# A change to a kernel

A Trainium2 kernel in raw Bass. Each change is traced through the code before it is run; then its result is given, and at the end why.

## The inputs

From the reference program:

~~~python
D_MODEL = 1024
BATCH = 1
SEQ = 512
DEPTH = 2
N_CONV_LAYERS = DEPTH // 2
N_ATTN_LAYERS = DEPTH - N_CONV_LAYERS
CONV_WIDTH = 3
HEAD_DIM = 64
N_HEADS = D_MODEL // HEAD_DIM
BRANCHES = ((128, 1), (512, 4), (2048, 16))
N_BRANCHES = len(BRANCHES)
Q_WIDTH = N_BRANCHES * N_HEADS * HEAD_DIM
D_FF = -(-8 * D_MODEL // (3 * 256)) * 256
ROPE_THETA = 10000.0
RMS_EPS = 1e-6
NEG_INF = -1e30
DEPTH_2 = 1
D_MIX = D_MODEL
N_Q_HEADS = 8
N_KV_HEADS = 2
Q_PER_KV = N_Q_HEADS // N_KV_HEADS
D_ATTN = N_Q_HEADS * HEAD_DIM
D_CONV = D_MIX - D_ATTN
CONV_WIDTH_2 = 31
WINDOW = 128
BLOCK = 128
N_BUCKETS = 32
MAX_EXACT = N_BUCKETS // 2
MAX_DISTANCE = 128
D_FF_2 = int(math.ceil(8 * D_MODEL / 3 / 256) * 256)
EPS = 1e-6
D_Q = N_Q_HEADS * HEAD_DIM
D_KV = N_KV_HEADS * HEAD_DIM
D_IN = D_Q + 2 * D_KV + 2 * D_CONV
_drawn_inputs = setup_inputs
def setup_inputs(seed=0):
    out = dict(first_inputs(seed))
    for name, value in second_inputs(seed + 1).items():
        if name != "x":
            out[name + "_2"] = value
    return out
def setup_inputs(seed=0):
    import zlib
    import numpy as np
    out = dict(_drawn_inputs(seed))
    spreads = {}
    factors = {'ffn_post_g_2': 3.055, 'conv_dw_b_2': 3.68, 'conv_ln_b_2': 7.568, 'attn_sinks_2': 8.0}
    for name, (base, spread) in spreads.items():
        noise = np.random.default_rng([zlib.crc32(name.encode()), seed]).standard_normal(out[name].shape)
        drawn = base * np.exp(spread * noise) if base else spread * noise
        out[name] = __import__('jax').numpy.asarray(drawn.astype(out[name].dtype))
    for name, factor in factors.items():
        out[name] = (out[name] * factor).astype(out[name].dtype)
    return out
~~~

## The kernel

This version passes the check below. Parts that the changes do not touch are left out, as marked.

~~~python
import itertools
import math
from contextlib import ExitStack
import numpy as np
import concourse.bass as bass
from concourse import mybir
F32 = mybir.dt.float32
F32R = mybir.dt.float32r
BF16 = mybir.dt.bfloat16
I32 = mybir.dt.int32
ACT = mybir.ActivationFunctionType
ALU = mybir.AluOpType
AX = mybir.AxisListType
P = 128
S = 512
# ... lines 16 to 18 left out
FC = D_FF // P
HD = 64
# ... lines 21 to 27 left out
PE_BLOCK = CB - 1
# ... lines 29 to 32 left out
GROUP = 9
# ... lines 34 to 36 left out
PIECES = [(0, 1), (1, 2), (2, 4), (4, 6), (6, 8)]
# ... lines 38 to 42 left out
QKV = DOWN_A + FC // 2
# ... lines 44 to 54 left out
EV_GROUP = 8
EV_CONV, EV_FFN_A = 0, 12
EV_QKV = EV_FFN_A + FC
# ... lines 58 to 67 left out
CDB = CDW + TAPS2 * CB
LNG = CDB + CB
# ... lines 70 to 72 left out
POST_GAIN = [None, G_MIX_POST, G_FFN_POST, G_MIX_POST + KC, G_FFN_POST + KC, G2_MIX_POST, G2_FFN_POST]
LAST_ROWS = [None, FFN_A - 1, QKV - 1, FFN_B - 1, IN2 - 1, FFN_C - 1, UNITS - 1]
KEPT = [(), (1, 2, 3), (1, 2, 3), (), (1, 2, 3), ()]
# ... lines 76 to 87 left out
HALVES = [slice(0, S // 2), slice(S // 2, S)]
PLAIN = 4
Q = S
QB11, QT1, QT3, QT2, QB22, QB21, QT4 = range(7)
RAW_OF = {QB11: 0, QT4: 1, QB22: 2, QB21: 3}
# ... lines 93 to 115 left out
class SelfOrder:
    def __init__(self, eng, sem):
        self.eng, self.sem, self.n, self.i, self.per = eng, sem, 0, None, 0
    def mark(self, ins):
        ins.then_inc(self.sem, 1)
        self.n += 1
# ... lines 122 to 124 left out
    def wait(self, back=0):
        self.eng.wait_ge(self.sem, self.value(back))
    def link(self, ins):
        self.mark(ins)
        self.wait()
    def enter(self, i, per):
        self.i, self.per, self.start = i, per, self.n
    def leave(self, turns):
        assert self.n - self.start == self.per, (self.n - self.start, self.per)
        self.i = None
# ... lines 135 to 143 stand in the diff
def interleaved(units, chunks):
    done = 0
    for n, (pair, names) in enumerate(GROUP_STEPS):
        for name in names:
            yield "step", pair, name
        upto = units * chunks * (n + 1) // len(GROUP_STEPS)
# ... lines 150 to 167 left out
def program(nc, x_t, pos, w_all, par, par2, masks, ident_c, zr_c, rel, onehot, skew, h_save, out_t):
    ctx = ExitStack()
    with ctx:
        cursor = [-(-nc.sbuf_base // 32) * 32]
        def sb(name, shape, dt=F32, at=None):
            size = int(np.prod(shape[1:])) * (2 if dt == BF16 else 4)
            if at is None:
                at = cursor[0]
                cursor[0] += -(-size // 32) * 32
            assert at + size <= nc.sbuf_usable_end, (name, at + size)
            return nc.alloc_sbuf_tensor_at(name, shape, dt, offset=at)
        def sem(name):
            return ctx.enter_context(nc.semaphore(name))
# ... lines 181 to 217 left out
        tail = region + 3 * K16
        u1 = sb("u1", [P, 2, S + 2], at=tail)
        cg = sb("cg", [P, 2, S], at=tail + 4160)
        cv = sb("cv", [P, 2, S], at=tail + 4160 + 4096)
        o_t = sb("o_t", [P, KC, S], at=region)
        qk = sb("qk", [P, 12, S], at=tail)
# ... lines 224 to 230 stand in the diff
        v2 = sb("v2", [P, 4, P], at=tail + 8192 + 2048)
        u2_at = tail + 8192 + 4096
        u2 = sb("u2", [P, CB, S + 32], at=u2_at)
        c2_at = u2_at + CB * (S + 32) * 4
        c2 = sb("c2", [P, CB, S], at=c2_at)
        bias2 = sb("bias2", [P, 8, 256], at=c2_at + CB * S * 4)
        par2_s = sb("par2_s", [P, P2COLS], at=c2_at + CB * S * 4 + 8192)
        sq = sb("sq", [P, KC, S], at=region + K16)
        work_at = cursor[0]
# ... lines 240 to 242 left out
        sin_t = sb("sin_t", [P, S])
        par_s = sb("par_s", [P, PCOLS])
        mask_b = sb("mask_b", [P, 3 * P], BF16)
        ident = sb("ident", [P, P])
        ident_b = sb("ident_b", [P, P], BF16)
        zr = sb("zr", [P, P + 3])
# ... lines 249 to 255 stand in the diff
        pt = sb("pt", [P, 2, 256], at=5 * S * 4 + work_at)
# ... lines 257 to 266 stand in the diff
        PADDED = TAPS2 - 1 + S
        u_hi = sb("u_hi", [P, PADDED], F32R, at=region + K16 + 4 * S * 4)
        u_lo = sb("u_lo", [P, PADDED], F32R, at=region + 2 * K16 + 4 * S * 4)
        rel_s = sb("rel_s", [P, 8], at=region)
        onehot_s = sb("onehot_s", [P, 384], at=region + 64)
        erow = sb("erow", [P, 384], at=region + 2048)
# ... lines 273 to 276 left out
        bank = [ctx.enter_context(nc.psum_tensor(f"bank{i}", [P, S], F32)) for i in range(8)]
# ... lines 278 to 281 left out
        evac = sem("evac")
# ... lines 283 to 346 left out
        at_exp = sem("at_exp")
        at_perm = sem("at_perm")
        at_diff = sem("at_diff")
        at_c0 = sem("at_c0")
        at_cm = sem("at_cm")
        at_scaled = sem("at_scaled")
# ... lines 353 to 359 stand in the diff
        b_row = sem("b_row")
        b_rowcopied = sem("b_rowcopied")
        b_scores = sem("b_scores")
        b_logits = sem("b_logits")
        b_negmax = sem("b_negmax")
# ... lines 365 to 396 left out
        dve_order = sem("dve_order")
        block = ctx.enter_context(nc.Block())
        PRE_GAIN = [G_MIX_PRE, G_FFN_PRE, None, G_FFN_PRE + KC, G2_MIX_PRE, G2_FFN_PRE]
        def parts_of(u):
            if not QKV <= u < ATT_OUT:
                return [(slice(0, UNIT), None)]
            lam = (u - QKV) % GROUP
            col = G_MIX_PRE + KC if lam < 6 and lam % 2 == 0 else G_KV
            if lam < 7:
                return [(slice(256 * k, 256 * k + 256), gain(col + k)) for k in range(KC)]
            half = KC // 2
            return [(slice(512 * k, 512 * k + 512), gain(col + half * (lam - 7) + k)) for k in range(half)]
# ... lines 409 to 423 left out
        def _(sp):
            for n in range(len(PIECES)):
# ... lines 426 to 428 left out
                if n >= 2:
                    first, last = PIECES[n]
                    sp.dma_start(h[:, first:last, :], x_t[first:last].rearrange("m p s -> p m s")).then_inc(first_x[n], 16)
            sp.dma_start(ident[:], ident_c).then_inc(tables_loaded, 16)
            sp.dma_start(zr[:], zr_c).then_inc(tables_loaded, 16)
            sp.dma_start(mask_f[:], masks).then_inc(tables_loaded, 16)
            sp.dma_start(pos_i[:], pos.to_broadcast([P, S])).then_inc(tables_loaded, 16)
# ... lines 436 to 441 left out
            for n, (hf, first, last) in enumerate(END_PARTS):
                sp.wait_ge(end_ready, n + 1)
                sp.dma_start(out_t[first:last, :, HALVES[hf]].rearrange("m p s -> p m s"),
                             h[:, first:last, HALVES[hf]]).then_inc(out_written, 16)
            sp.wait_ge(out_written, 16 * len(END_PARTS))
        @block.gpsimd
        def _(pool):
# ... lines 449 to 451 left out
            for n in range(8):
                pool.wait_ge(unit_done, CONV_IN + 4 + n)
                pool.dma_start(skew[n:n + 1], erow[n:n + 1, :].unsqueeze(1).to_broadcast([1, P, 384])).then_inc(skew_written, 16)
# ... lines 455 to 462 left out
        def _(act):
# ... lines 464 to 476 left out
            def round_parts(u, parts, last):
                for part, g in parts:
                    ins = nc.scalar.activation(w_hi[slot(u)][:, part], w_raw[u % 2][:, part], ACT.Copy,
                                               scale=1.0 if g is None else g)
# ... lines 481 to 490 left out
            def post_norm(t):
                for i, m in enumerate(Y_ORDER[t]):
# ... lines 493 to 500 left out
                    if t == 3:
                        dst = y_sq[:, i, :]
                    else:
                        dst = work[:, ACC if i == 0 else 1 + i % 2, :]
# ... lines 505 to 517 left out
            def pre_norm_hi(t, m, c=slice(0, S)):
                scale = 1.0 if PRE_GAIN[t] is None else gain(PRE_GAIN[t] + m)
# ... lines 520 to 545 left out
            def ffn(fi, t, u0, ev):
# ... lines 547 to 549 left out
                def forms():
                    act.wait_ge(unit_done, u0 + 2)
                    for n, (src, dst) in enumerate(((1, FS2), (2, FS3), (0, FS1), (3, FS4))):
                        act.wait_ge(x_formed, 4 * fi + (2, 3, 3, 4)[n])
                        nc.scalar.activation(form_hi[dst][:], x_sum[src][:], ACT.Copy,
                                             scale=-1.0 if dst == FS2 else 1.0).then_inc(form_rounded, 1)
                def round_quarter(l, q, i=None):
                    p, f = (u0 + l) % 2, l % 2
                    src = w_sum[f][:, quarter(q)] if q in (QT1, QT3, QT2) else w_raw[p][:, quarter(RAW_OF[q])]
# ... lines 559 to 606 left out
                for pair in range(2):
                    act.wait_ge(evac, ev + 2 * pair + 1)
# ... lines 609 to 638 left out
            def ff_round(fi, c):
                act.wait_ge(ff_made, 11 * fi + c + 1)
                nc.scalar.activation(ring_hi[ring_of(c)][:].rearrange("p a s -> p (a s)"), ff[:, c, :],
                                     ACT.Copy).then_inc(ffhi_done, 1)
# ... lines 643 to 655 left out
            for n, (first, last) in enumerate(PIECES[:2]):
                act.dma_start(h[:, first:last, :],
                              x_t[first:last].rearrange("m p s -> p m s")).then_inc(first_x[n], 16)
# ... lines 659 to 664 left out
            for n, (first, last) in enumerate(PIECES):
                act.wait_ge(first_landed[n], 16 if n == 0 else 32)
                for p in range(2):
# ... lines 668 to 672 left out
                    ins = nc.scalar.activation(w_hi[p][:, piece(n)], w_raw[p][:, piece(n)], ACT.Copy)
# ... lines 674 to 679 left out
                for m in range(first, last):
# ... lines 681 to 684 left out
            for l in range(12):
                if l == 5:
                    for n, dst in enumerate((sin_t, cos_t)):
                        act.wait_ge(angle_ready, n + 1)
                        nc.scalar.activation(dst[:], (work[:, 4, :], work[:, 5, :])[n], ACT.Sin).then_inc(trig_done, 1)
                    nc.scalar.preload_act_table_set("natural_log_exp_and_others")
                if l % 3 == 2:
                    for m in range(2):
                        b = 2 * (l // 3) + m
                        act.wait_ge(mixf_ready, b + 1)
                        nc.scalar.activation(mix_hi[:, b, :], cg[:, m, :], ACT.Copy).then_inc(mixhi_done, 1)
# ... lines 696 to 708 left out
            def attend(group, pair, name):
                def cnt(per, n):
                    return pair_count(group, pair, per, n)
                if name[0] == "S":
                    for it, a in itertools.product(SCORED[name], range(2)):
                        act.wait_ge(at_negmax, cnt(16, 2 * it + a + 1))
# ... lines 715 to 733 stand in the diff
                    for j in range(4):
                        at = 64 * (j % 2) + 32 * half
                        act.dma_start(qk[at:at + 32, j // 2::2, :],
                                      qk_next[32 * j:32 * j + 32, half::2, :]).then_inc(qk_moved, 16)
            for lam in range(2, GROUP - 2):
                round_unit(QKV + lam + 2)
# ... lines 740 to 751 left out
            def mix_hi_block(b):
                act.wait_ge(at_out, 2 * b + 3)
                nc.scalar.activation(mix_hi[:, b, :], o_t[:, b, :], ACT.Copy).then_inc(mixhi_done, 1)
# ... lines 755 to 759 left out
            for n, (pair, names) in enumerate(GROUP_STEPS):
                for name in names:
                    attend(3, pair, name)
# ... lines 763 to 769 left out
                if fill and fill[0] == 0 and fill[2]:
# ... lines 771 to 775 left out
                    nc.scalar.activation(part[:, m, :], bank[2 + m % 2][:], ACT.Copy).then_inc(fill_saved, 1)
# ... lines 777 to 789 left out
            for l in range(7):
                if l in (1, 3):
                    for m in range(2):
                        act.wait_ge(evac, EV_IN2 + l + 1)
# ... lines 794 to 796 left out
                if l == 4:
                    act.wait_ge(gated, 1)
                    nc.scalar.activation(u_hi[:], u2[:, PE_BLOCK, 0:PADDED],
                                         ACT.Copy).then_inc(uhi_done, 1)
                    nc.scalar.preload_act_table_set("natural_log_exp_and_others")
            def exponentials(t):
# ... lines 803 to 805 left out
                for hh in range(8):
                    nc.scalar.activation(x[:, hh, lo:256], x[:, hh, lo:256], ACT.Exp, scale=-1.0,
                                         bias=nm2s[t % 2][:, hh:hh + 1],
                                         accum_out=l2s[t % 2][:, hh:hh + 1]).then_inc(b_exp, 1)
                nc.scalar.activation(es2s[t % 2], es2s[t % 2], ACT.Exp).then_inc(b_exp, 1)
            def tile_hi(t):
                act.wait_ge(b_av, t + 1)
                nc.scalar.activation(mix_hi[:, 0:4, t * P:(t + 1) * P],
                                     bank[6][:].rearrange("p (b c) -> p b c", b=4),
                                     ACT.Copy).then_inc(mixhi_done, 1)
            act.wait_ge(v_turned, 1)
            nc.scalar.activation(v2[:].rearrange("p t c -> p (t c)"), bank[4][:], ACT.Copy).then_inc(v2_ready, 1)
            exponentials(0)
            for t in range(4):
# ... lines 820 to 822 left out
                for hh in range(DVE_HEADS[t], 8):
                    act.wait_ge(b_exp, 9 * t + hh + 1)
                    nc.scalar.activation(x[:, hh, lo:256], x[:, hh, lo:256], ACT.Copy,
                                         scale=rl2[:, hh:hh + 1]).then_inc(b_prob, 1)
                if t:
                    act.wait_ge(b_av, t)
                for n in range(4):
# ... lines 830 to 834 left out
                    elif n == 2 and t == 3:
                        act.wait_ge(unit_done, DIAG2 + 2)
                        nc.scalar.activation(c2[:, PE_BLOCK, :], bank[7][:], ACT.Identity,
                                             bias=par2_s[:, CDB + PE_BLOCK:CDB + PE_BLOCK + 1]).then_inc(pe_conv_taken, 1)
                    if n % 2 == 0:
                        act.wait_ge(b_trans, 2 * t + n // 2 + 1)
                    dst = pt2[:, n, :].rearrange("p (h k) -> p h k", h=2)[:, :, lo:256]
                    nc.scalar.activation(dst, bank[4 + n % 2][:].rearrange("p (h k) -> p h k", h=2)[:, :, lo:256],
                                         ACT.Copy).then_inc(b_ptcopy, 1)
# ... lines 844 to 861 left out
            for b in range(CB):
                act.wait_ge(ln_scaled, b + 1)
                nc.scalar.activation(c2[:, b, :], c2[:, b, :], ACT.Silu, bias=par2_s[:, LNB + b:LNB + b + 1],
                                     scale=par2_s[:, LNG + b:LNG + b + 1]).then_inc(z_done, 1)
# ... lines 866 to 882 left out
            def end_square(hf, m):
                act.wait_ge(end_done, 7 * hf + m + 1)
                if m == 0:
                    dst, src = work[:, ACC, :], bank[0][:]
                else:
# ... lines 888 to 892 left out
                    dst, src = work[:, row, HALVES[half]], bank[m][:, HALVES[hf]]
                nc.scalar.activation(dst, src, ACT.Square).then_inc(end_sq, 1)
            def end_copy(hf, m):
                c = slice(0, S) if m == 0 else HALVES[hf]
                nc.scalar.activation(y[:, m, c], bank[m][:, c], ACT.Copy,
                                     scale=gain(POST_GAIN[6] + m)).then_inc(end_copied, 1)
# ... lines 899 to 914 left out
        def _(dve):
# ... lines 916 to 969 left out
            def post_norm(t):
# ... lines 971 to 975 left out
                def weights_rest(i):
                    if t < 5 and i in pieces:
# ... lines 978 to 980 left out
                        first, last = pieces[i]
# ... lines 982 to 1016 left out
            def residual(t, m, c=slice(0, S)):
                src = bank[m][:, c] if m in KEPT[t] else y[:, m, c]
# ... lines 1019 to 1045 left out
            def ffn(fi, t, u0, ev):
# ... lines 1047 to 1098 left out
                def split_quarters(l, step, i=None):
# ... lines 1100 to 1109 left out
                    src = (raw[:, quarter(0)], w_sum[f][:, cols], raw[:, 2 * Q:4 * Q], raw[:, quarter(RAW_OF[QT4])])[step]
                    v.tensor_tensor(f_lo[f][:, cols], src, f_hi[f][:, cols].bitcast(F32),
                                    ALU.subtract).then_inc(w_split if step == 3 else q_split, 1)
                def out_crossed(l, i=None):
                    n, at = l - PLAIN, 4 * (l % 2)
                    first, mixed, side, crossed = kept[l % 2]
# ... lines 1116 to 1223 left out
            v.tensor_scalar(erow[0:8, :], bank[2][0:8, 0:384], HD ** 0.5, None, ALU.mult).then_inc(b_rowcopied, 1)
# ... lines 1225 to 1227 left out
            v.tensor_copy(ident_b[:], ident[:]).then_inc(casts_ready, 1)
            def rotary_angles():
                order.link(v.tensor_copy(work[:, 3, :], pos_i[:]))
                order.link(v.tensor_scalar(ang[:], work[:, 3, :], gain(INV_FREQ), None, ALU.mult))
                for n in range(2):
                    r = work[:, 4 + n, :]
                    order.link(v.tensor_scalar(turn[:], ang[:], 1.0 / (2 * math.pi), 0.25 * n, ALU.mult, ALU.add))
                    src = ang[:]
                    for part in (TWO_PI_1, TWO_PI_2, TWO_PI_3):
                        order.link(v.scalar_tensor_tensor(r, turn[:], -part, src, ALU.mult, ALU.add))
                        src = r
# ... lines 1239 to 1242 left out
            for l in range(12):
# ... lines 1244 to 1248 left out
                if l % 3 == 0:
                    if l == 0:
                        order.link(v.tensor_tensor(work[:, 2, :], r_pre[:], r_pre[:], ALU.mult))
                    for m in range(2):
                        ins = scaled(work[:, m, :], b[m][:], work[:, 2, :])
                        if m:
                            ins.then_inc(evac, 1)
                        else:
                            order.mark(ins)
                elif l % 3 == 1:
                    dve.wait_ge(evac, l)
                    for m in range(2):
                        ins = scaled(u1[:, m, 2:S + 2], b[m][:], work[:, m, :])
                        if m:
                            ins.then_inc(evac, 1)
                        else:
                            order.mark(ins)
                    dve.wait_ge(evac, l + 1)
                    order.wait()
                    for tap in range(TAPS1):
                        for m in range(2):
                            w = gain(CONVW + tap * KC + 2 * g3 + m)
                            src = u1[:, m, tap:tap + S]
# ... lines 1272 to 1277 left out
                else:
                    if g3:
                        dve.wait_ge(mixhi_done, 2 * g3)
                    for m in range(2):
                        ins = scaled(cg[:, m, :], b[m][:])
                        if m:
                            ins.then_inc(evac, 1)
                        else:
                            order.mark(ins)
                    order.wait()
                    dve.wait_ge(evac, l + 1)
                    for m in range(2):
                        v.tensor_tensor(cg[:, m, :], cg[:, m, :], cv[:, m, :], ALU.mult).then_inc(mixf_ready, 1)
# ... lines 1291 to 1306 left out
            v.tensor_tensor(cos_t[:], cos_t[:], r_pre[:], ALU.mult)
            order.mark(v.tensor_tensor(sin_t[:], sin_t[:], r_pre[:], ALU.mult))
            order.wait()
            v.memset(cm, 0.0).then_inc(at_out, 1)
            def rotate_first(lam, b, group):
                f = 1.0 if lam % 2 else HD ** -0.5
                if group or lam:
                    dve.wait_ge(rope_done, 6 * group + lam)
                v.scalar_tensor_tensor(turned[:, 0, :], b[0][:], f, cos_t[:], ALU.mult, ALU.mult)
                return v.scalar_tensor_tensor(turned[:, 3, :], b[0][:], f, sin_t[:], ALU.mult, ALU.mult)
            def rotate_second(lam, b, group):
                br, is_k = lam // 2, lam % 2
                f = 1.0 if is_k else HD ** -0.5
                dst = [qk_next[:, 4 * br + 2 * is_k + n, :] for n in range(2)]
                if br:
                    dst = [d.rearrange("p (r n) -> p n r", r=4) for d in dst]
                def seen(slot):
                    t_ = turned[:, slot, :]
                    return t_.rearrange("p (n r) -> p n r", r=4) if br else t_
                v.scalar_tensor_tensor(turned[:, 1, :], b[1][:], f, sin_t[:], ALU.mult, ALU.mult)
                v.scalar_tensor_tensor(turned[:, 2, :], b[1][:], f, cos_t[:], ALU.mult, ALU.mult).then_inc(evac, 1)
                dve.wait_ge(evac, EV_QKV + EV_GROUP * group + lam + 1)
# ... lines 1329 to 1337 stand in the diff
                    ins = take_v(0, t, V0_BANKS[t // 2][:, (t % 2) * 256:(t % 2) * 256 + 256])
                ins.then_inc(evac, 1)
            def take_v12(t):
                for br in (1, 2):
                    ins = take_v(br, t, V12_BANKS[t][:, (br - 1) * 256:br * 256])
                ins.then_inc(evac if t == 3 else v12_taken, 1)
            def take_v12_banks(group):
                for t in range(3):
                    dve.wait_ge(v12_bank, 3 * group + t + 1)
                    take_v12(t)
            def attend(group, pair, name):
                def cnt(per, n):
                    return pair_count(group, pair, per, n)
                if name[0] == "S":
                    if name == "S0":
                        dve.wait_ge(at_out, cnt(2, 1))
                    for it, a in itertools.product(SCORED[name], range(2)):
# ... lines 1355 to 1357 left out
                        dve.wait_ge(at_scores, cnt(8, 2 * (it // 2) + a + 1))
                        if it >= 6:
                            dve.wait_ge(at_trans, cnt(16, 2 * (it - 6) + a + 1))
                        v.tensor_tensor_reduce(p_slot(it, a)[:, lo:256], scores_of(it, a, lo),
                                               mask_b[:, m0:m0 + 256 - lo], -1.0,
                                               -NEG if it < 4 else nm0r[:, n:n + 1], ALU.add, ALU.min,
                                               (nm0 if it < 4 else nm)[:, n:n + 1]).then_inc(at_negmax, 1)
                    if pair == 0 and name == "S1":
                        take_v12(3)
                    if name == "S7":
# ... lines 1368 to 1374 stand in the diff
                    k = ITEM_ORDER[it]
                    lo = P if it == 0 else 0
                    for a in range(2):
                        dve.wait_ge(at_trans, cnt(16, 2 * k + a + 1))
                        if k:
                            dve.wait_ge(at_av, cnt(16, 2 * (k - 1) + a + 1))
                        if it < 4:
                            c = (256 - lo) // P
                            src = bank[4 + a][:, lo:256].rearrange("p (c i r) -> p c r i", c=c, r=4)
                            dst = pt[:, a, lo:256].rearrange("p (c r i) -> p c r i", c=c, r=4)
                            if c == 1:
                                v.tensor_copy(dst[:, 0], src[:, 0]).then_inc(at_ptcopy, 1)
                            else:
                                v.tensor_copy(dst, src).then_inc(at_ptcopy, 1)
                        else:
                            v.tensor_copy(pt[:, a, :], bank[4 + a][:, 0:256]).then_inc(at_ptcopy, 1)
                elif name == "FACTOR":
                    dve.wait_ge(at_c0, cnt(1, 1))
                    for j in range(4):
                        rows = slice(32 * j, 32 * j + 32)
                        dst = cm[rows, :].rearrange("p (r j a) -> p r j a", r=4, j=4)[:, :, j, :]
# ... lines 1396 to 1402 stand in the diff
                        for a in range(2):
# ... lines 1404 to 1418 stand in the diff
                if lam < 6:
                    rotate_first(lam, banks_of(lam), 0)
                    rotate_second(lam, banks_of(lam), 0)
                elif lam == 6:
                    v.tensor_copy(r_col[:], bank[2][:, 0:8]).then_inc(rcol_ready, 1)
# ... lines 1424 to 1432 stand in the diff
                    rest_unit(QKV + GROUP)
            for g in range(1, 4):
                u0 = QKV + GROUP * g
                if g > 1:
                    rest_unit(u0)
# ... lines 1438 to 1444 left out
                for kind, x, step in interleaved(6, 16):
                    if kind == "step":
                        attend(g - 1, x, step)
                        if (x, step) == (1, "S0"):
# ... lines 1449 to 1461 left out
            def mix_lo_block(b):
                dve.wait_ge(mixhi_done, KC + b + 1)
                v.tensor_tensor(mix_lo[:, b, :], o_t[:, b, :], mix_hi[:, b, :].bitcast(F32),
# ... lines 1465 to 1470 left out
            for n, (pair, names) in enumerate(GROUP_STEPS):
                if n == 31:
                    dve.wait_ge(at_av, 16 * KC)
                    dve.wait_ge(w_rounded, FFN_B + 2)
                    rest_parts(FFN_B + 1, quarters(FFN_B + 1)[0:2], False)
                for name in names:
                    attend(3, pair, name)
# ... lines 1478 to 1497 left out
                if FILL_B <= n < FILL_B + KC and n != 25:
                    for m in (5, 6) if n == 26 else (n - FILL_B,):
# ... lines 1500 to 1504 left out
                        v.tensor_tensor(part[:, m, :], part[:, m, :], bank[2 + m % 2][:],
                                        ALU.add).then_inc(fill_added, 1)
# ... lines 1507 to 1519 left out
            first = [(tap, 0) for tap in range(10, TAPS2)]
# ... lines 1521 to 1529 left out
            def conv_taps(n):
                for tap, b in [taps.pop(0) for _ in range(min(n, len(taps)))]:
                    w = par2_s[:, CDW + tap * CB + b:CDW + tap * CB + b + 1]
                    src = u2[:, b, tap:tap + S]
# ... lines 1534 to 1539 left out
            def conv_signal():
                order.wait()
                v.tensor_copy(st[:, 64:65], st[:, 0:1]).then_inc(conv_ready, 1)
# ... lines 1543 to 1671 left out
            def end_scale(hf, q):
                rows, c = end_rows(hf, q)
# ... lines 1674 to 1695 left out
        def _(pe):
            mm = nc.tensor.matmul
# ... lines 1698 to 1854 left out
            def rows(u, c, hi, lo, start=False, i=None, per=2, taken={}, banks=range(KC), base=None):
# ... lines 1856 to 1987 left out
            def attend(group, pair, name):
                def cnt(per, n):
                    return pair_count(group, pair, per, n)
                if name[0] == "S":
                    first = int(name[1])
                    if first % 2:
                        return
                    for a in range(2):
                        if first:
                            pe.wait_ge(at_negmax, cnt(16, 2 * (first - 1) + a + 1))
                    parts = []
                    for it in (first, first + 1):
                        t = it % 4
                        keys = slice((t - 1) * P if t else 0, (t + 1) * P)
                        if it < 4:
                            parts.append((t, 0, keys, P if it == 0 else 0))
                        else:
                            parts += [(t, br, slice(t * P, (t + 1) * P), (br - 1) * P) for br in (1, 2)]
                    for n, (t, br, keys, lo) in enumerate(parts):
                        for a in range(2):
                            rows_ = slice(HD * a, HD * a + HD)
                            at = 256 * (t % 2) + lo
                            ins = mm(bank[a][:, at:at + keys.stop - keys.start], qk[rows_, 4 * br + pair, t * P:(t + 1) * P],
                                     qk[rows_, 4 * br + 2 + pair, keys], start=True, stop=True)
                            if n == len(parts) - 1:
                                ins.then_inc(at_scores, 1)
                elif name[0] == "T":
                    it = int(name[1])
                    k = ITEM_ORDER[it]
                    for a in range(2):
                        if it < 4:
                            pe.wait_ge(at_scaled, cnt(8, 2 * it + a + 1))
                        else:
                            pe.wait_ge(at_exp, cnt(16, 2 * it + a + 1))
                        src = p_slot(it, a)
                        if k:
                            pe.wait_ge(at_ptcopy, cnt(16, 2 * (k - 1) + a + 1))
                        elif pair == 0:
                            pe.wait_ge(v12_taken, 3 * group + 2)
                        for c in range(1 if it == 0 else 0, 2):
                            ins = nc.tensor.transpose(bank[4 + a][:, c * P:(c + 1) * P],
                                                      src[:, c * P:(c + 1) * P], ident[:])
                        ins.then_inc(at_trans, 1)
                elif name[0] == "V":
                    it = int(name[1])
                    k = ITEM_ORDER[it]
                    t = it % 4
                    if k == 0:
# ... lines 2036 to 2056 stand in the diff
                    pe.wait_ge(at_negmax, cnt(16, 8))
                    for r in range(4):
                        for j in range(4):
# ... lines 2060 to 2065 stand in the diff
                        ins = mm(bank[5][:, 0:8], zr[:, 3 - r:3 - r + P], cm[:, 8 * r:8 * r + 8],
                                 start=r == 0, stop=r == 3)
                    ins.then_inc(at_perm, 1)
            for lam in range(2, 6):
                if lam == 3:
                    pe.wait_ge(xr_ready, 3)
                unit(QKV + lam, lam, EV_QKV)
            pe.wait_ge(evac, EV_QKV + 4)
            for n in range(8):
                cols = slice(n, S, 4) if n < 4 else slice((n - 4) * P, (n - 3) * P)
                ins = mm(bank[2][:, n:n + 1], r_pre[0:1, cols], ones[0:1, 0:1], start=True, stop=True)
            ins.then_inc(rcol_ps, 1)
            v0_unit(QKV + 6)
            pe.wait_ge(evac, EV_QKV + 6)
            v12_unit(QKV + 7, 0)
            v12_unit(QKV + 8, 1)
            for g in range(1, 4):
                u0 = QKV + GROUP * g
                pe.wait_ge(evac, EV_QKV + EV_GROUP * g - 1)
                pe.wait_ge(qk_moved, MOVE * g)
                for kind, x, step in interleaved(6, 16):
                    if kind == "step":
                        attend(g - 1, x, step)
                    elif kind == "chunk":
# ... lines 2090 to 2093 left out
                        elif step == KC and x:
                            pe.wait_ge(evac, EV_QKV + EV_GROUP * g + x)
# ... lines 2096 to 2102 left out
                pe.wait_ge(at_ptcopy, 32 * g)
                pe.wait_ge(at_out, 1 + 4 * g)
                v12_unit(u0 + 7, 0)
                v12_unit(u0 + 8, 1)
            def fill_bank(stage, m, half):
                if stage == 0:
# ... lines 2109 to 2114 left out
                    first = half
                else:
# ... lines 2117 to 2122 left out
                    first = 2
# ... lines 2124 to 2128 left out
            pe.wait_ge(evac, EV_QKV + 4 * EV_GROUP - 1)
# ... lines 2130 to 2148 left out
            for m in range(2, KC):
                if m == 2:
                    pe.wait_ge(fill_added, KC)
                elif m == 4:
                    pe.wait_ge(at_ptcopy, 16 * KC)
                elif m == 6:
                    pe.wait_ge(at_out, 2 * KC + 1)
# ... lines 2156 to 2165 left out
            pe.wait_ge(evac, EV_IN2 + 6)
# ... lines 2167 to 2176 left out
            def scores2(t):
# ... lines 2178 to 2180 left out
                for b in range(4):
                    for kv in range(2):
                        rows_ = slice(HD * kv, HD * kv + HD)
# ... lines 2184 to 2326 left out
        for br in range(3):
# ... lines 2328 to 2355 left out
def constants():
# ... lines 2357 to 2362 left out
    ident = np.eye(P, dtype=np.float32)
# ... lines 2364 to 2373 left out
    return masks, ident, zr, onehot, np.tile(inv_freq, 4)[:, None]
def kernel(**inputs):
# ... lines 2376 to 2378 left out
    masks, ident, zr, onehot, inv_freq = constants()
# ... lines 2380 to 2408 left out
~~~

## The check

Each version is built for the chip and then run in the instruction-level simulator with its race detector on. The run must end, and the outputs must be finite and agree with the reference within bounds. A version can fail by a data race, a semaphore race, a deadlock, NaN or inf, wrong values, a read of memory that it has not written, or a refusal by the build. The simulator fills memory that was never written with NaN and refuses most reads of bytes that still belong to an earlier tile.

## Change 1, to the kernel above

~~~diff
--- before.py
+++ after.py
@@ -135,9 +135,9 @@
         self.n = self.start + self.per * turns
 def run(i, per, v):
     return v if i is None else per * i + v
-PAIR_STEPS = (["S0"], ["S1"], ["S2"], ["S3"], ["MAXPERM", "S4"], ["T4", "S5"], ["V4", "T5", "S6"],
-              ["V5", "T6", "S7"], ["V6", "T7", "FACTOR"], ["V7", "FACTORPERM"], ["T0"], ["V0", "T1"],
-              ["V1", "T2"], ["V2", "T3"], ["V3"], ["OUT"])
+PAIR_STEPS = (["S0"], ["S1"], ["S2"], ["S3"], ["MAXPERM", "S4"], ["LPERM", "T4", "S5"], ["V4", "T5", "S6"],
+              ["V5", "T6", "S7"], ["V6", "T7", "FACTOR"], ["V7", "FACTORPERM"], ["T0", "LSUM"], ["V0", "T1", "LWIDE"],
+              ["V1", "T2"], ["V2", "T3", "LTURN"], ["V3", "LROW"], ["OUT"])
 SCORED = {"S0": (0, 1), "S1": (), "S2": (2, 3), "S3": (), "S4": (4, 5), "S5": (), "S6": (6,), "S7": (7,)}
 ITEM_ORDER = {4: 0, 5: 1, 6: 2, 7: 3, 0: 4, 1: 5, 2: 6, 3: 7}
 GROUP_STEPS = [(pair, names) for pair in range(2) for names in PAIR_STEPS]
@@ -224,7 +224,9 @@
         qk_next = sb("qk_next", [P, 12, S], at=region + K16)
         turned = sb("turned", [P, 4, S], at=region + K16 + 12 * S * 4)
         v_at = tail + 12 * S * 4
-        v1s = [sb(f"v1s{b}", [P, 4, 2, 3 * HD], at=v_at + b * 4 * 2 * 3 * HD * 4) for b in range(3)]
+        v1s = [sb(f"v1s{b}", [P, 4, 2, P], at=v_at + b * 4 * 2 * P * 4) for b in range(3)]
+        l_wide = sb("l_wide", [P, 8, HD], at=v_at + 3 * 4 * 2 * P * 4)
+        l_row = sb("l_row", [P, S], at=v_at + 3 * 4 * 2 * P * 4 + S * 4)
         p2s = [sb(f"p2s{n}", [P, 8, 256], at=region + 8192 * n) for n in range(2)]
         q2 = sb("q2", [P, 4, S], at=tail)
         k2 = sb("k2", [P, S], at=tail + 8192)
@@ -249,7 +251,7 @@
         ones = sb("ones", [P, P])
         eps_t = sb("eps_t", [P, 1])
         r_col = sb("r_col", [P, 8])
-        st = sb("st", [P, 96])
+        st = sb("st", [P, 112])
         ACC, TMP, RQ = 0, 3, 5
         p0 = sb("p0", [P, 2, 4, 256], at=work_at)
         pq = sb("pq", [P, 2, 256], at=4 * S * 4 + work_at)
@@ -257,10 +259,10 @@
         r_pre_p = r_pre[:].rearrange("p (a k) -> p a k", a=2)
         def p_slot(it, a):
             return p0[:, a, it, :] if it < 4 else pq[:, a, :] if it % 2 == 0 else r_pre_p[:, a, :]
-        ln_l = sb("ln_l", [P, 2, S], at=work_at)
         pt2 = sb("pt2", [P, 4, S], at=work_at)
         nm0, nm0r, nm, c0, c0n, cm, cdiff = (st[:, 0:8], st[:, 8:16], st[:, 16:24], st[:, 24:32],
                                       st[:, 32:40], st[:, 40:72], st[:, 72:80])
+        l0, l_dil, l_all, l_inv = st[:, 80:88], st[:, 88:96], st[:, 96:104], st[:, 104:112]
         nm2s, l2s, es2s = [[st[:, at + 8 * n:at + 8 * n + 8] for n in range(2)] for at in (0, 16, 32)]
         nsink, rl2 = st[:, 48:56], st[:, 56:64]
         ln_squares = p2s[0]
@@ -353,7 +355,10 @@
         at_trans = sem("at_trans")
         at_ptcopy = sem("at_ptcopy")
         at_av = sem("at_av")
-        at_rl = sem("at_rl")
+        at_lsum = sem("at_lsum")
+        at_lwide = sem("at_lwide")
+        at_lturn = sem("at_lturn")
+        at_lrow = sem("at_lrow")
         at_out = sem("at_out")
         v12_bank = sem("v12_bank")
         v12_taken = sem("v12_taken")
@@ -715,19 +720,17 @@
                         part = p_slot(it, a)[:, P if it == 0 else 0:256]
                         n = 2 * (it % 4) + a
                         nc.scalar.activation(part, part, ACT.Exp, scale=-1.0,
-                                             bias=(nm0 if it < 4 else nm)[:, n:n + 1]).then_inc(at_exp, 1)
+                                             bias=(nm0 if it < 4 else nm)[:, n:n + 1],
+                                             accum_out=(l0 if it < 4 else l_dil)[:, n:n + 1]).then_inc(at_exp, 1)
                 elif name == "FACTOR":
                     act.wait_ge(at_diff, cnt(1, 1))
                     nc.scalar.activation(c0, cdiff, ACT.Exp).then_inc(at_c0, 1)
-                elif name == "V3":
-                    for a in range(2):
-                        act.wait_ge(at_av, cnt(16, 15 + a))
-                        l_rows = slice(HD, P) if a == 0 else slice(0, HD)
-                        o_rows = slice(0, HD) if a == 0 else slice(HD, P)
-                        nc.scalar.activation(ln_l[o_rows, a, :], bank[6 + a][l_rows, :], ACT.Ln).then_inc(at_rl, 1)
-                        act.wait_ge(at_rl, cnt(4, 2 * a + 1))
-                        nc.scalar.activation(ln_l[o_rows, a, :], ln_l[o_rows, a, :], ACT.Exp,
-                                             scale=-1.0).then_inc(at_rl, 1)
+                elif name == "LWIDE":
+                    act.wait_ge(at_lsum, cnt(1, 1))
+                    nc.scalar.activation(l_wide[:], l_inv.unsqueeze(2).to_broadcast([P, 8, HD]), ACT.Copy).then_inc(at_lwide, 1)
+                elif name == "LROW":
+                    act.wait_ge(at_lturn, cnt(1, 1))
+                    nc.scalar.activation(l_row[:], bank[7][:], ACT.Copy).then_inc(at_lrow, 1)
             def move_qk(group):
                 act.wait_ge(rope_done, 6 * group + 6)
                 for half in range(2):
@@ -1329,9 +1332,9 @@
                 v.tensor_tensor(dst[0], seen(0), seen(1), ALU.subtract)
                 v.tensor_tensor(dst[1], seen(2), seen(3), ALU.add).then_inc(rope_done, 1)
             def take_v(br, t, src):
-                src = src.rearrange("p (a c d) -> p a c d", a=2, c=2)
+                src = src.rearrange("p (a d) -> p a d", a=2)
                 col = r_col[:, (4 if br == 0 else 0) + t:(4 if br == 0 else 0) + t + 1]
-                dst = v1s[br][:, t, :, :].rearrange("p a (c d) -> p a c d", c=3)[:, :, 0:3:2, :]
+                dst = v1s[br][:, t, :, :]
                 return v.tensor_scalar(dst, src, col, None, ALU.mult)
             def take_v0():
                 for t in range(4):
@@ -1368,7 +1371,7 @@
                         dve.wait_ge(at_negmax, cnt(16, 16))
                         v.tensor_tensor(cdiff, nm, nm0r, ALU.subtract).then_inc(at_diff, 1)
                 elif name == "MAXPERM":
-                    dve.wait_ge(at_perm, cnt(2, 1))
+                    dve.wait_ge(at_perm, cnt(3, 1))
                     order.link(v.tensor_copy(nm0r, bank[4][:, 0:8]))
                 elif name[0] == "T":
                     it = int(name[1])
@@ -1396,7 +1399,7 @@
                         ins = v.tensor_copy(dst, c0[rows, :].rearrange("p (r a) -> p r a", r=4))
                     ins.then_inc(at_cm, 1)
                 elif name == "FACTORPERM":
-                    dve.wait_ge(at_perm, cnt(2, 2))
+                    dve.wait_ge(at_perm, cnt(3, 3))
                     order.link(v.tensor_copy(c0n, bank[5][:, 0:8]))
                     for t in range(4):
                         lo = P if t == 0 else 0
@@ -1404,15 +1407,18 @@
                             dve.wait_ge(at_exp, cnt(16, 2 * t + a + 1))
                             v.tensor_scalar(p0[:, a, t, lo:256], p0[:, a, t, lo:256],
                                             c0n[:, 2 * t + a:2 * t + a + 1], None, ALU.mult).then_inc(at_scaled, 1)
+                elif name == "LSUM":
+                    dve.wait_ge(at_perm, cnt(3, 2))
+                    order.link(v.tensor_tensor(l_all, bank[4][:, 256:264], c0, ALU.mult))
+                    dve.wait_ge(at_exp, cnt(16, 16))
+                    order.link(v.tensor_tensor(l_all, l_all, l_dil, ALU.add))
+                    v.reciprocal(l_inv, l_all).then_inc(at_lsum, 1)
                 elif name == "OUT":
-                    for a in range(2):
-                        dve.wait_ge(at_rl, cnt(4, 2 * a + 2))
-                        rows = slice(0, HD) if a == 0 else slice(HD, P)
-                        blk = 2 * group + pair
-                        dst = o_t[rows, blk, :].rearrange("p (n r) -> p r n", r=4)
-                        v.tensor_tensor(dst, bank[6 + a][rows, :].rearrange("p (r n) -> p r n", r=4),
-                                        ln_l[rows, a, :].rearrange("p (r n) -> p r n", r=4),
-                                        ALU.mult).then_inc(at_out, 1)
+                    dve.wait_ge(at_lrow, cnt(1, 1))
+                    dve.wait_ge(at_av, cnt(16, 16))
+                    dst = o_t[:, 2 * group + pair, :].rearrange("p (n r) -> p r n", r=4)
+                    v.tensor_tensor(dst, bank[6][:].rearrange("p (r n) -> p r n", r=4),
+                                    l_row[:].rearrange("p (r n) -> p r n", r=4), ALU.mult).then_inc(at_out, 2)
             for lam in range(GROUP):
                 if lam < 7:
                     dve.wait_ge(unit_done, QKV + lam + 1)
@@ -1424,9 +1430,6 @@
                     dve.wait_ge(rcol_ready, 1)
                     order.wait()
                     take_v0()
-                if lam == 3:
-                    for b in range(3):
-                        order.mark(v.memset(v1s[b][:, :, :, HD:2 * HD], 1.0))
                 if 2 <= lam <= GROUP - 3:
                     rest_unit(QKV + lam + 2)
                 if lam == 7:
@@ -2036,21 +2039,25 @@
                         pe.wait_ge(at_out, cnt(2, 1))
                         if pair == 0:
                             pe.wait_ge(evac, EV_QKV + EV_GROUP * (group + 1))
-                    for a in range(2):
-                        pe.wait_ge(at_ptcopy, cnt(16, 2 * k + a + 1))
-                        for c in range(1 if it == 0 else 0, 2):
-                            br = 0 if it < 4 else 1 + c
-                            tile = t - 1 + c if it < 4 else t
-                            vv = v1s[br][:, tile, pair, a * HD:a * HD + P]
+                    first = 1 if it == 0 else 0
+                    for c in range(first, 2):
+                        br = 0 if it < 4 else 1 + c
+                        tile = t - 1 + c if it < 4 else t
+                        for a in range(2):
+                            if c == first:
+                                pe.wait_ge(at_ptcopy, cnt(16, 2 * k + a + 1))
+                            rows_ = slice(HD * a, HD * a + HD)
+                            vv = v1s[br][:, tile, pair, rows_]
                             rhs = pt[:, a, c * P:(c + 1) * P]
                             if it < 4:
-                                out = bank[6 + a][:].rearrange("p (r n) -> p r n", r=4)[:, :, 32 * t:32 * t + 32]
+                                out = bank[6][rows_, :].rearrange("p (r n) -> p r n", r=4)[:, :, 32 * t:32 * t + 32]
                                 rhs = rhs.rearrange("p (r i) -> p r i", r=4)
                             else:
-                                out = bank[6 + a][:, t * P:(t + 1) * P]
+                                out = bank[6][rows_, t * P:(t + 1) * P]
                             ins = mm(out, vv, rhs, start=k == 0 and c == 0, stop=k == 7 and c == 1,
                                      skip_group_check=True)
-                        ins.then_inc(at_av, 1)
+                            if c == 1:
+                                ins.then_inc(at_av, 1)
                 elif name == "MAXPERM":
                     if pair == 0:
                         pe.wait_ge(v12_taken, 3 * group + 1)
@@ -2060,6 +2067,19 @@
                             ins = mm(bank[4][32 * j:32 * j + 32, 2 * r:2 * r + 2], ident[:, r::4],
                                      nm0[:, 2 * j:2 * j + 2], start=True, stop=True)
                     ins.then_inc(at_perm, 1)
+                elif name == "LPERM":
+                    pe.wait_ge(at_exp, cnt(16, 8))
+                    for r in range(4):
+                        for j in range(4):
+                            ins = mm(bank[4][32 * j:32 * j + 32, 256 + 2 * r:258 + 2 * r], ident[:, r::4],
+                                     l0[:, 2 * j:2 * j + 2], start=True, stop=True)
+                    ins.then_inc(at_perm, 1)
+                elif name == "LTURN":
+                    pe.wait_ge(at_lwide, cnt(1, 1))
+                    for t in range(4):
+                        ins = nc.tensor.transpose(bank[7][:, t * P:(t + 1) * P],
+                                                  l_wide[:, 2 * t:2 * t + 2, :].rearrange("p a d -> p (a d)"), ident[:])
+                    ins.then_inc(at_lturn, 1)
                 elif name == "FACTORPERM":
                     pe.wait_ge(at_cm, cnt(1, 1))
                     for r in range(4):
~~~

### Trace

1. The diff, hunk by hunk.
 - PAIR_STEPS gains LPERM, LSUM, LWIDE, LTURN and LROW.
 - `v1s` shrinks to `[P,4,2,P]`; `l_wide` and `l_row` are placed behind it.
 - `st` grows from 96 to 112 columns; `ln_l` goes; `l0, l_dil, l_all, l_inv` take columns 80:112.
 - `at_rl` is replaced by `at_lsum, at_lwide, at_lturn, at_lrow`.
 - ACT: Exp gains `accum_out`; the Ln/Exp of V3 goes; LWIDE and LROW arrive.
 - DVE: `take_v` writes dense; `at_perm` counts 3 per pair; LSUM is new; OUT is one instruction with `then_inc(at_out, 2)`; the ones memset goes.
 - PE: V writes only bank 6, 64 rows per head; LPERM writes bank 4 columns 256:264; LTURN writes bank 7.

2. Space. The old `v1s` took 3·4·2·192·4 = 18432 bytes. The new one takes 3·4·2·128·4 = 12288, and 2048 + 2048 more gives 16384, inside the old range. `st` adds 64 bytes, too little to need a sum. The waits of the DMAs that later refill this range (`bias2`, `par2_s`) are left out. LTURN, the last reader of `l_wide`, precedes V3 on PE, so a wait for all 128 `at_av` would cover it.

3. `take_v`. The source has 256 columns, split `(a d)` with a=2 pairs and d=128; the destination is `[P,2,128]`. V takes `v1s[br][:, tile, pair, rows_]`, columns 64a to 64a+64, which is head a. Every byte read by V is written, so the removed ones are not missed. The memset carried only an `order.mark`, and the count follows the marks issued.

4. V and `start`. Item 4 has k=0, so `start=k == 0 and c == 0` falls on item 4, c=0, once per head. Head 0 writes partitions 0:64 of bank 6 and head 1 writes 64:128. By the Trainium skill's page on PSUM, a first matmul clears the bits of the bank only on the quadrants it writes, so head 1 does not clear head 0's bits. Items 5, 6, 7 then overwrite clear columns, and items 0 to 3 accumulate. `at_av` rises at c==1 for a=0 and then a=1, so it still totals 16 per pair, and `pt[:, a, :]` is released only after its last read. This closes.

5. The arithmetic. Items 0 to 3 put sums into `l0[:, 2t+a]` in natural query order. LPERM uses the same `ident[:, r::4]` and `2 * j` slices as MAXPERM, so its output is in the order of `nm0r` and `c0`. `l_all = permuted l0 * c0 + l_dil` matches `p0` scaled by `c0n`. LWIDE repeats each reciprocal 64 times. LTURN turns `l_wide[:, 2t:2t+2, :]` into rows `(a d)` and columns of tile t, the layout of bank 6. The values agree.

6. Semaphores and deadlock. LSUM waits `cnt(3, 2)` after DVE already passed `cnt(3, 3)`. LPERM waits for 8 exps: items 0 to 3 times two heads, all from S0 and S2 on ACT. LTURN needs LWIDE, LWIDE needs LSUM, and LSUM needs only earlier PE steps, so no cycle appears. OUT adds 2 per pair, so `1 + 4 * g` and `2 * b + 3` still hold. The Trainium skill states compute increments by 1; whether the builder refuses `then_inc(at_out, 2)` is not shown.

7. Bank 7 and `l_row` across pairs. The next pair's V4 on PE waits `at_out, cnt(2, 1)`. OUT waits `at_lrow`, which follows the read of bank 7. The next LTURN is behind that V4, so both bank 7 and `l_row` are released in order. `l0` and `l_dil` are rewritten only after next-pair `at_negmax`, and DVE's S0 waits `at_out` behind OUT. These close.

8. Bank 4 at LPERM. MAXPERM writes `bank[4][..., 2r:2r+2]`, and DVE reads it with `v.tensor_copy(nm0r, bank[4][:, 0:8])` after `at_perm` 1. PE continues with S4, whose waits are `at_negmax` 7 and 8, already met, and then LPERM, whose only wait is `at_exp, cnt(16, 8)`. Does `at_exp` 8 imply that the `nm0r` copy is complete? The exps of items 0 to 3 use `bias=(nm0 ...)`, available from `at_negmax` 8, and not `nm0r`. From `at_negmax` 8 two chains start: ACT to `at_exp` 8 to LPERM, and PE MAXPERM to `at_perm` to the DVE copy. The printed lines join them nowhere before LPERM writes.

9. Was it joined before? T4 was the next PE writer of bank 4. It waits `at_exp` 9, the exp of item 4, which needs `at_negmax` 9. That reduce uses `nm0r[:, n:n + 1]` and follows `order.link` on the copy. T4 was therefore ordered; LPERM stands in front of T4 and lacks that wait.

10. Bank 4 at LSUM. DVE reads `bank[4][:, 256:264]` after its T0 copies, `at_ptcopy` 9 and 10 of the pair. PE's V0 waits for those same 9 and 10, and T1 waits `at_ptcopy` 9 and 10 plus `at_scaled`, all met before LSUM runs. T1 then transposes into `bank[4][:, 0:256]`. The first `at_lsum` wait is on ACT, and PE meets its effect only at LTURN, after T1, T2 and T3. A second unordered pair follows: a PE write against a DVE read in one bank.

11. Do the disjoint columns save these? MAXPERM's 0:8 and LPERM's 256:264 share no byte, nor do T1's 0:256 and LSUM's 256:264, so the values survive at byte level. The Trainium skill's page on PSUM says that two engines on the same bank and quadrant at once collide even on disjoint columns, and that guarding must be by bank and quadrant, not by address. Both accesses in each pair cover all four quadrants of bank 4. The check counts a PSUM bank conflict as a data race.

12. The scores show the same discipline: S fills both halves of `bank[a]` for two items before one `at_scores`, and the next fill waits for the second item's reduce. The halves are never written while the other half is read. LPERM and LSUM break that pattern.

13. Ranking. The first fault met is LPERM's write to bank 4 against the unordered DVE copy into `nm0r`, in the first pair of group 0; the second is T1 against LSUM. Both are missing orders in the code, though the exact moment of overlap depends on timing, and S4's matmuls may separate the first pair in time. Values, counts, space and waits elsewhere close. The forecast is a bank conflict on bank 4, with some chance of a pass if accesses are compared only by byte.

Verdict before the run: it fails with a data race (chance of passing: 30 in 100).

### Result

The version failed with a data race.

~~~text
PsumBankConflict: PSUM bank conflict (core 0): PE WRITE(bank4) and the earlier DVE READ(bank4) both use PSUM bank 4, partitions 0-31, and nothing orders them: the earlier instruction is DVE instruction #642 and engine PE is only synchronized with DVE instructions through #633.
Prior Instruction I-3698 : DVE TensorCopy wait:S[at_perm]>=1 out=[dt.float32@st_141_set+8:[[112, 128], [1, 8]]] in=[dt.float32@bank4_set:[[512, 128], [1, 8]]]  update:S[dve_order]++1
Current Instruction I-9402 :  PE Matmult wait:S[at_exp]>=8 out=[dt.float32@bank4_set+256:[[512, 32], [1, 2]]] in=[dt.float32@st_141_set+80:[[112, 128], [1, 2]], dt.float32@ident_135_set:[[128, 128], [4, 32]]] start_tensor_calc=True stop_tensor_calc=True tile_size=(128, 32) tile_position=(0, 0) 
~~~

## Trying a fix

Step 8 found this: LPERM's matmul, I-9402, waits only `at_exp` 8, while the `nm0r` copy, I-3698, reads bank 4; PE has observed DVE only through #633, not #642. LPERM needs T4's `at_exp` 9. Step 10's LSUM read also needs to precede `at_scaled`, which T0 awaits.

~~~diff
--- before.py
+++ after.py
@@ -137,5 +137,5 @@
     return v if i is None else per * i + v
 PAIR_STEPS = (["S0"], ["S1"], ["S2"], ["S3"], ["MAXPERM", "S4"], ["LPERM", "T4", "S5"], ["V4", "T5", "S6"],
-              ["V5", "T6", "S7"], ["V6", "T7", "FACTOR"], ["V7", "FACTORPERM"], ["T0", "LSUM"], ["V0", "T1", "LWIDE"],
+              ["V5", "T6", "S7"], ["V6", "T7", "FACTOR"], ["V7", "LSUM", "FACTORPERM"], ["T0"], ["V0", "T1", "LWIDE"],
               ["V1", "T2"], ["V2", "T3", "LTURN"], ["V3", "LROW"], ["OUT"])
 SCORED = {"S0": (0, 1), "S1": (), "S2": (2, 3), "S3": (), "S4": (4, 5), "S5": (), "S6": (6,), "S7": (7,)}
@@ -2069,5 +2069,5 @@
                     ins.then_inc(at_perm, 1)
                 elif name == "LPERM":
-                    pe.wait_ge(at_exp, cnt(16, 8))
+                    pe.wait_ge(at_exp, cnt(16, 9))
                     for r in range(4):
                         for j in range(4):
~~~

The ninth exp follows a reduce issued after the linked `nm0r` copy, so LPERM is ordered. LSUM now runs after DVE's T7 copies and before any `at_scaled`; T7 and T0 therefore bracket its bank 4 read. Its `c0` and 16 exps are already available, and step and semaphore totals are unchanged. S4's scores precede LPERM, so no wait cycle forms. Remaining risks are left-out users of bank 7 or the refilled storage, and the dense layout's numerical result. Chance of passing: 82 in 100.

The patched version passed the check.

The pass confirms that the check finds no conflict with both hunks in; neither was tested alone, and the patched version was not run on a chip. The patch cures the fault and keeps the whole change. It gives up LPERM's chance to run before item 4's first exp, for which T4 behind it waits anyway, and it puts LSUM's instructions in front of FACTORPERM's scaling of `p0` on DVE. "needs to precede `at_scaled`" is too strong: a wait for `at_lsum` before T1 would also order LSUM's read.

## Why change 1 failed

The deciding rule, on the Trainium skill's PSUM page, goes by bank and quadrant; disjoint columns do not help. In the passing kernel the next writer of bank 4 after the `nm0r` copy was T4. Its `at_exp` 9 needs the item 4 reduce, which comes after the copy's `order.link`.

By the skill page the chip does not arbitrate, so an overlap there raises an error and the colliding read mostly returns wrong data; whether these two would overlap in time on the chip is not shown.

The trace in hindsight. Step 8 decided it, with step 9 naming T4's lost protection and step 11 the bank rule.

Step 6 is false in "LSUM needs only earlier PE steps": LSUM also waits `at_exp, cnt(16, 16)`, which ACT increments. No cycle follows.

The second fault, T1 against LSUM in step 10, holds by the code, but no run reached it. The patched version lacks it, since LSUM's read now comes before the `at_scaled` increments that T0 awaits. LTURN is PE's first order through `at_lsum`, as step 10 says, but not its first order after LSUM's read: V1 and T2 already wait for `at_ptcopy` 11 and 12, which DVE issues behind LSUM's `order.link`, so only T1 is unordered.

The message settles step 13's doubt about comparison by byte. The patched version's pass settles `then_inc(at_out, 2)` for this build and simulator. Step 2's refill waits rested on left-out lines and covered `l_wide`, not OUT's later read of `l_row`.

To carry over. When a change puts a new matmul result into spare columns of a PSUM bank in use, check that the waits up to it imply the end of every earlier access by another engine to the quadrants it writes, and that each later access to those quadrants on another engine than the reader, reads included, waits for the matmul unless it is PE's own, and either is ordered before the read of the new result, as T7 is, or waits for that read. Disjoint columns do not order them.
